# A change to a kernel

A Trainium2 kernel in raw Bass. Each change is traced through the code before it is run; then its result is given, and at the end why.

## The inputs

From the reference program:

~~~python
D_MODEL = 1024
BATCH = 1
SEQ = 256
DEPTH = 4
N_MIXERS = 3
EPS = 1e-6
SB_HEAD_DIM = 64
SB_HEADS = D_MODEL // SB_HEAD_DIM
Q_BLOCK = 128
CHUNK = 128
SG_WIDTH = D_MODEL
SG_GROUPS = 8
SG_HEAD_DIM = SG_WIDTH // SG_GROUPS
SSM_GROUP = 16
SSM_GROUPS = D_MODEL // SSM_GROUP
SSM_STATE = 64
DT_MIN = 1e-3
DT_MAX = 1e-1
D_FF = 2816
CONV_K = 3
N_A = (DEPTH + 2) // 3
N_B = (DEPTH + 1) // 3
N_C = DEPTH // 3
DEPTH_2 = 1
GRID_W = 64
CTX_LEN = 256
ROPE_THETA = 10000.0
V_HEAD_DIM = 128
QK_NOPE_DIM = 128
QK_ROPE_DIM = 64
Q_LORA_RANK = 256
KV_LORA_RANK = 256
MLA_HEADS = D_MODEL // (2 * V_HEAD_DIM)
MLA_WIDTH = MLA_HEADS * V_HEAD_DIM
QK_HEAD_DIM = QK_NOPE_DIM + QK_ROPE_DIM
HGRN_KEY_DIM = 128
HGRN_VAL_DIM = 128
HGRN_HEADS = D_MODEL // (2 * HGRN_VAL_DIM)
HGRN_WIDTH = HGRN_HEADS * HGRN_KEY_DIM
CHUNK_2 = 64
MIX_WIDTH = MLA_WIDTH + HGRN_HEADS * HGRN_VAL_DIM
IN_COLS = sum(IN_SIZES)
D_FF_2 = -(-8 * D_MODEL // (3 * 256)) * 256
_drawn_inputs = setup_inputs
def setup_inputs(seed=0):
    out = dict(first_inputs(seed))
    for name, value in second_inputs(seed + 1).items():
        if name != "x":
            out[name + "_2"] = value
    return out
def setup_inputs(seed=0):
    import zlib
    import numpy as np
    out = dict(_drawn_inputs(seed))
    spreads = {}
    factors = {'sg_norm_g': 2.915,
     'ssm_lam_re': 8.0,
     'ssm_log_dt': 2.725,
     'ssm_b_re': 3.581,
     'ssm_b_im': 3.573,
     'ssm_c_re': 3.613,
     'ssm_c_im': 3.474,
     'ffn_conv_b': 4.426,
     'ctx_2': 4.007,
     'g_norm_mix_2': 3.686,
     'g_norm_ffn_2': 3.736,
     'g_q_norm_2': 8.0,
     'w_uq_2': 2.977,
     'g_kv_norm_2': 8.0,
     'lb_fwd_2': 7.446,
     'lb_bwd_2': 8.0,
     'g_hgrn_norm_2': 8.0}
    for name, (base, spread) in spreads.items():
        noise = np.random.default_rng([zlib.crc32(name.encode()), seed]).standard_normal(out[name].shape)
        drawn = base * np.exp(spread * noise) if base else spread * noise
        out[name] = __import__('jax').numpy.asarray(drawn.astype(out[name].dtype))
    for name, factor in factors.items():
        out[name] = (out[name] * factor).astype(out[name].dtype)
    return out
~~~

## The kernel

This version passes the check below. Parts that the changes do not touch are left out, as marked.

~~~python
from contextlib import ExitStack
import numpy as np
import concourse.bass as bass
from concourse import mybir
F32 = mybir.dt.float32
R32 = mybir.dt.float32r
BF16 = mybir.dt.bfloat16
ALU = mybir.AluOpType
ACT = mybir.ActivationFunctionType
AX = mybir.AxisListType
P = 128
T = 256
D = 1024
KT = D // P
EPS = 1e-6
UNIT = 2048
RING = 3
FF = 2816
FT = FF // P
HEADS = 16
PLAN = [("qkv", 12), ("wo", 4), ("ffn", 33), ("sg", 8), ("wo", 4), ("ffn", 33), ("ssm", 4),
        ("mod", 8), ("glu", 8), ("ffn", 33), ("qkv", 12), ("wo", 4), ("ffn", 33),
        ("in2", 14), ("wo", 4), ("ffn", 33)]
STARTS = [sum(n for _, n in PLAN[:i]) for i in range(len(PLAN) + 1)]
UNITS = STARTS[-1]
MODS = (STARTS[7], 8),
ATT0, ATT1 = STARTS[0], STARTS[10]
LATE = tuple(range(8, 16)) + (16,) + tuple(range(8))
def split_index(u):
    return u - sum(min(max(u - m, 0), n) for m, n in MODS)
def unit_of(s):
    for m, n in MODS:
        if s >= m:
            s += n
    return s
def is_mod(u):
    return any(m <= u < m + n for m, n in MODS)
def parts(n, cut):
    return [(i, min(i + 2, n)) for i in range(0, n, 2)] if cut else [(0, n)]
def step5(s):
    return s % 2, s // 2
def quarters(d):
    first, second, whole = slice(0, CH // 2), slice(CH // 2, CH), slice(0, CH)
    return ((first, whole), (second, second)) if d == 0 else ((first, first), (second, whole))
def vector_columns():
    at, n = {}, 0
    for name, k in (("norm_g", 4 * 2 * KT), ("final_norm_g", KT), ("sg_norm_g", KT), ("ssm_d", KT),
                    ("conv", 4 * 2 * FT * 4), ("b_mod", 6 * KT), ("g_mix", KT), ("g_ffn", KT),
                    ("g_q", 2), ("g_kv", 2), ("lb_fwd", 8), ("lb_bwd", 8), ("g_on", 1),
                    ("g_final", KT), ("c", 2 * KT), ("eps", 1),
                    ("lam_re", 32), ("lam_im", 32), ("log_dt", 32)):
        at[name] = n
        n += k
    return at, n
VC, NVEC = vector_columns()
GAINS = VC["sg_norm_g"]
CI, CNU, CNO, CON, CMK, CTR, CRT, CTB, CRO = 0, 128, 256, 384, 512, 640, 768, 832, 896
NCST = 960
QHEADS = 4
NOPE, ROPE = 128, 64
CH = 64
IN0 = STARTS[13]
RAW_USED = (IN0 + 6, IN0 + 7)
ITEMS, OUT0 = IN0 + 8, IN0 + 14
class Tally:
    def __init__(self):
        self.u = 0
        self.s = 0
        self.pp = 0
        self.norm = 0
        self.op = 0
        self.up = 0
        self.hid = 0
        self.acc = 0
        self.att = 0
        self.xn = 0
# ... lines 77 to 82 stand in the diff
        def sb(name, shape, dt=F32):
            return ctx.enter_context(nc.sbuf_tensor(name, shape, dt))
        def sem(name):
            return ctx.enter_context(nc.semaphore(name))
        raw = sb("raw", [P, RING, UNIT])
        whi = sb("whi", [P, RING, UNIT], R32)
        wlo = sb("wlo", [P, RING, UNIT], R32)
        XH = sb("XH", [P, KT, 2 * T], R32)
        XL = sb("XL", [P, KT, 2 * T], R32)
        HH = sb("HH", [P, 2, T], R32)
        HL = sb("HL", [P, 2, T], R32)
        XT = sb("XT", [P, KT, T])
        AR = sb("AR", [P, 20480])
        VEC = sb("VEC", [P, NVEC])
        CST = sb("CST", [P, NCST])
        MKB = sb("MKB", [P, P], BF16)
        IDB = sb("IDB", [P, P], BF16)
        ZB = sb("ZB", [P, 512], BF16)
        MODV = sb("MODV", [P, 6 * KT, 2])
        MODG = sb("MODG", [P, 2, KT, 2])
        SM = sb("SM", [P, 512])
        PS = ctx.enter_context(nc.psum_tensor("PS", [P, 8, 512], F32))
        def ar(off, *shape):
            n = int(np.prod(shape))
            v = AR[:, off:off + n]
            if len(shape) == 2:
                return v.rearrange("p (a b) -> p a b", b=shape[1])
            if len(shape) == 3:
                return v.rearrange("p (a b c) -> p a b c", b=shape[1], c=shape[2])
            return v
        ident, negU, negones, ones = (CST[:, o:o + P] for o in (CI, CNU, CNO, CON))
        tril = CST[:, CTR:CTR + P]
        rt = CST[:, CRT:CRT + 64]
        def vcol(name, i):
            return VEC[:, VC[name] + i:VC[name] + i + 1]
        SCP = SM[:, 256:512].rearrange("p (k s) -> p k s", s=32)
        MROW = AR[:, 2048:2560]
        CROW = AR[:, 0:D]
        CSS, CRMS, CINV = (AR[:, 1840 + 2 * i:1842 + 2 * i] for i in range(3))
        ML = AR[:, 2048:4096], AR[:, 4096:6144]
        UA = ar(0, 2, 2, T)
        DG = AR[:, 1024:1280]
        SQ = ar(2048, KT, T)
        CA = ar(4096, 2, 2, T)
        SG = ar(5120, 2, T)
        HID = ar(5632, 2, T)
        RMS = SM[:, 0:T]
        RSTD = SM[:, T:2 * T]
        RSTX = AR[:, 1280:1536]
        B0 = 6144
        XN = ar(B0, KT, T)
        GG, GX = ar(1536, KT, 2), AR[:, 1552:1560]
        R1, I1, R11, R2, I2, I12 = (AR[:, 1560 + 2 * i:1562 + 2 * i] for i in range(6))
        DG1 = AR[:, 1576:1832]
        RMSC, RCOL = SM[:, 248:250], SM[:, 250:252]
        QK = ar(B0, 2 * KT, T)
        V = ar(B0 + 4096, 2, D)
        ZC = ar(B0 + 6144, 2, 768)
        EX = ar(B0 + 7680, 2, 768)
        LN = ar(B0 + 9216, 2, 768)
        SP = ar(B0 + 10752, 2, 768)
        WB = ar(B0 + 12288, 2, 768)
        GV = ar(B0, 2, D)
        GU = ar(B0 + 2048, KT, T)
        GS = ar(B0 + 4096, KT, T)
        GW = ar(B0 + 6144, 8, P)
        GB = ar(B0 + 7168, 8, P)
        GJ = ar(B0 + 8192, 2, D)
        TC = ar(B0 + 12288, 32, 64)
        TS = ar(B0 + 10240, 32, 64)
        MG = ar(B0 + 4096, 32, 64)
        U5 = ar(B0 + 6144, KT, T)
        CRE = ar(B0 + 8192, 32, 32)
        CIM = ar(B0 + 9216, 32, 32)
        BX = [[ar(B0 + 2048 * (1 - ph) + 1024 * ri, KT, P) for ri in range(2)] for ph in range(2)]
        C2RE, C2IM = ar(4096, 32, 32), ar(5120, 32, 32)
        C2D = [ar(B0 + 7168 + 512 * i, 32, 16) for i in range(2)]
        SBC = ar(B0 + 2048, 32, 64)
        PHT = ar(4096, 32, 64)
        PHN = ar(2048, 32, 64)
# ... lines 163 to 212 left out
        names = ["const_in", "vec_in", "x_in", "sg_in", "s5_in", "w_hi", "w_lo", "w_used", "pp_taken",
# ... lines 214 to 228 left out
        S = {n: sem(n) for n in names}
# ... lines 230 to 232 left out
        def _(sp):
# ... lines 234 to 241 left out
            def load(u0, j, it=None):
# ... lines 243 to 245 left out
                if is_mod(before):
                    sp.wait_ge(S["w_used"], before + 1 + step)
                else:
                    sp.wait_ge(S["w_lo"], split_index(before) + 1 + step)
                    if before in RAW_USED:
                        sp.wait_ge(S["w_used"], before + 1)
# ... lines 252 to 292 left out
        def _(act):
            t = Tally()
            def split_hi(s, it=None):
# ... lines 296 to 298 left out
                if s >= RING:
                    act.wait_ge(S["w_used"], unit_of(s - RING) + 1 + RING * step)
# ... lines 301 to 305 left out
            def used(u, step=0):
                act.wait_ge(S["w_used"], u + 1 + step)
# ... lines 308 to 325 left out
            def norm(shift=None, at=0):
                rms()
                for k in range(KT):
                    act.wait_ge(S["xn_ready"], t.xn + 1)
                    t.xn += 1
                    if shift is None:
                        act.activation(XH[:, k, at:at + T], XN[:, k, :], ACT.Copy).then_inc(S["op_hi"], 1)
                    else:
                        sh = MODV[:, shift[0] + k, shift[1]:shift[1] + 1]
                        act.activation(XH[:, k, at:at + T], XN[:, k, :], ACT.Identity, bias=sh)\
# ... lines 336 to 346 left out
            def scales():
                ahead(t.u)
                act.wait_ge(S["col_sum"], t.free + 1)
                act.activation(RMSC, PS[:, 6, 0:2], ACT.Sqrt, bias=vcol("eps", 0), scale=1.0 / D)\
                    .then_inc(S["rmsc_ready"], 1)
                t.free += 1
                if t.free == 8:
# ... lines 354 to 380 left out
            def ffn(layer, conv=True, aside=None, tail=None, then=None):
                u0, q0, up0, hid0 = t.u, t.pp, t.up, t.hid
                def up(j, it=None):
# ... lines 384 to 395 left out
                    else:
                        act.wait_ge(S["w_used"], u + 1 + 3 * k)
                        act.activation(SG[:, j % 2, :], PS[:, 4 + (q0 + j) % 2, T:2 * T], ACT.Silu)\
                            .then_inc(S["silu_ready"], 1)
                def hidden(h, it=None):
                    k = 0 if it is None else it
                    act.wait_ge(S["hid_ready"] if conv else S["pp_taken"], (up0 if conv else q0) + 2 * h + 2 + 2 * k)
                    if h > 0:
                        act.wait_ge(S["w_used"], u0 + 2 + 3 * h + 3 * k)
                    act.activation(HH[:, :, :], HID, ACT.Copy).then_inc(S["hh_ready"], 1)
                if conv:
                    scales()
# ... lines 408 to 449 left out
            def attention(i):
                scales()
# ... lines 452 to 457 left out
                act.wait_ge(S["rcol_ready"], t.free)
# ... lines 459 to 489 left out
            def gating(i):
                scales()
                act.wait_ge(S["rcol_ready"], t.free)
# ... lines 493 to 540 left out
            def state_space(i):
                scales()
# ... lines 543 to 769 left out
        def _(dve):
# ... lines 771 to 781 left out
            def used(u):
                dve.wait_ge(S["w_used"], u + 1)
# ... lines 784 to 791 left out
            def norm(g, src=XT, shift=None, at=0):
                rstd()
                for k in range(KT + 1):
# ... lines 795 to 797 left out
                    if k >= 1:
                        m = k - 1
                        if shift is None:
                            low(XL[:, m, at:at + T], XN[:, m, :], XH[:, m, at:at + T], t.op + k)
                        else:
                            dve.wait_ge(S["op_hi"], t.op + k)
                            sh = MODV[:, shift[0] + m, shift[1]:shift[1] + 1]
                            dve.scalar_tensor_tensor(XL[:, m, at:at + T], XN[:, m, :], sh,
                                                     XH[:, m, at:at + T].bitcast(F32), ALU.add, ALU.subtract)\
# ... lines 807 to 812 left out
            def scales():
                ahead(t.u)
                dve.wait_ge(S["rmsc_ready"], t.free + 1)
                dve.reciprocal(RCOL, RMSC).then_inc(S["rcol_ready"], 1)
                dve.wait_ge(S["rcol_ready"], t.free + 1)
# ... lines 818 to 820 left out
                if t.free == 7:
                    dve.wait_ge(S["ctx_rms"], 1)
                    dve.reciprocal(CINV, CRMS).then_inc(S["ctx_inv"], 1)
                dve.wait_ge(S["row_sum"], t.free + 1)
                dve.tensor_copy(RSTD, PS[:, 6, T:2 * T]).then_inc(S["rstd_row"], 1)
                dve.wait_ge(S["rstd_row"], t.free + 1)
                t.free += 1
                if t.free == 8:
# ... lines 829 to 943 left out
            def ffn(layer, conv=True, aside=None, then=None):
                u0, q0, up0, hid0 = t.u, t.pp, t.up, t.hid
                def take(j, it=None):
# ... lines 947 to 949 left out
                    dve.wait_ge(S["w_used"], u + 1 + 3 * k)
# ... lines 951 to 982 left out
                if conv:
                    scales()
# ... lines 985 to 1039 left out
            def attention(i):
                scales()
# ... lines 1042 to 1100 left out
            def gating(i):
                scales()
# ... lines 1103 to 1159 left out
            def state_space(i):
                scales()
# ... lines 1162 to 1242 left out
                dve.wait_ge(S["w_used"], sum(MODS[0]))
# ... lines 1244 to 1265 left out
            def last_mixer():
# ... lines 1267 to 1308 left out
                def context_sums(d, part):
# ... lines 1310 to 1312 left out
                    for h in (2 * part, 2 * part + 1):
                        for half in range(2):
                            lo = P * ((1 - half) if d == 0 else half)
                            first = lo + P - 1 if d == 0 else lo
                            before = first + 1 if d == 0 else first - 1
# ... lines 1318 to 1335 left out
                def differences(d):
                    b = CB[d].rearrange("p h (c t) -> p (h c) t", t=CH)
                    mid, end = (CH // 2, 0) if d else (CH // 2 - 1, CH - 1)
                    for tt, at in ((GL[d][:, 1], mid), (GL[d][:, 0], end)):
                        ins = dve.tensor_tensor(tt.rearrange("p h (c t) -> p (h c) t", t=CH), b,
                                                b[:, :, at:at + 1].broadcast_to([P, 16, CH]), ALU.subtract)
                        if at == mid:
# ... lines 1343 to 1426 left out
                def masked(d):
                    a4 = PS[:, 2 + 2 * d:4 + 2 * d, :].rearrange("p b (h q) -> p b h q", h=4)
                    for e in (1 - d, d):
# ... lines 1430 to 1433 left out
                        for rows, cols in quarters(d):
                            rr = slice(r.start + rows.start, r.start + rows.stop)
                            cc = slice(r.start + cols.start, r.start + cols.stop)
                            ins = dve.tensor_tensor(
                                ATS[d][rr, :, :, cc], a4[rr, :, :, cc],
                                mask[rows, cols].unsqueeze(1).unsqueeze(1).broadcast_to([CH // 2, 2, 4, cols.stop - cols.start]),
# ... lines 1440 to 1473 left out
                for mp in range(4):
                    ahead(t.u)
                    used(t.u)
                    for m in (2 * mp, 2 * mp + 1):
                        b = PS[:, 4 + t.pp % 2, (m % 2) * T:(m % 2 + 1) * T]
                        ins = dve.scalar_tensor_tensor(XT[:, m, :], b, MODV[:, 2 * KT + m, 0:1], XT[:, m, :],
                                                       ALU.mult, ALU.add)
                    ins.then_inc(S["pp_taken"], 1)
                    t.u += 1
                    t.pp += 1
            dve.memset(ZB[:, :], 0.0).then_inc(S["setup"], 1)
            dve.wait_ge(S["const_in"], 16)
            dve.tensor_copy(IDB[:, :], ident).then_inc(S["setup"], 1)
            dve.tensor_copy(MKB[:, :], CST[:, CMK:CMK + P]).then_inc(S["setup"], 1)
            dve.wait_ge(S["gain_in"], 16)
            for k in range(KT):
                if k == 4:
                    split_lo(0)
                    t.s += 1
                fresh_low(0, k)
            t.op += KT
            dve.wait_ge(S["vec_in"], 16)
            link(dve.tensor_scalar(LR, LR, -1e-4, None, ALU.min))
            link(dve.tensor_tensor(DEN, LR, LR, ALU.mult))
            link(dve.tensor_tensor(DENI, LI, LI, ALU.mult))
            link(dve.tensor_tensor(DEN, DEN, DENI, ALU.add))
            dve.reciprocal(DEN, DEN).then_inc(S["s5_den"], 1)
            attention(1)
            ffn(0, then=2)
            gating(3)
            ffn(1, then=4)
            state_space(5)
            ffn(2, then=6)
            attention(7)
            gains_twice()
            ffn(3, aside=context_operand)
            t.op += KT
            norm_twice()
            last_mixer()
            norm(mod_gain(1, 0), XT, (3 * KT, 0))
            ffn(0, conv=False)
            norm_stream("g_final")
        @block.tensor
        def _(pe):
            t = Tally()
            def product(dst, stat, mov, first, last, **kw):
                (sh, sl), (mh, ml) = stat, mov
                pe.matmul(dst, sh, mh, start=first, stop=False, **kw)
                pe.matmul(dst, sh, ml, start=False, stop=False, **kw)
                return pe.matmul(dst, sl, mh, start=False, stop=last, **kw)
            def w(slot, a, b):
                return whi[:, slot, a:b], wlo[:, slot, a:b]
            def x(k, a=0, b=T):
                return XH[:, k, a:b], XL[:, k, a:b]
            def modulation(g, bank):
                pe.wait_ge(w_loaded[t.u % RING], 16 * (t.u // RING + 1))
                for k in range(KT):
                    mm = pe.matmul(PS[32 * (g // 2):32 * (g // 2) + 32, bank, (g % 2) * 256:(g % 2) * 256 + 256],
                                   SCP[:, k, :], raw[:, t.u % RING, k * 256:(k + 1) * 256],
                                   start=(k == 0), stop=(k == KT - 1))
                mm.then_inc(S["w_used"], 1)
                t.u += 1
            def modulation_turned(n, bank):
                pe.wait_ge(S["mod_rows"], n + 1)
                rows = ident.rearrange("p (q r) -> p q r", r=32)[:, :, 0:2]
                for c in range(4):
                    mm = pe.matmul(PS[:, bank, 8 * c:8 * c + 8], MROW[:, c * P:(c + 1) * P], rows,
                                   start=True, stop=True)
                mm.then_inc(S["mod_sum"], 1)
            def fresh_bank():
                if t.pp >= 2:
                    pe.wait_ge(S["pp_taken"], t.pp - 1)
                t.pp += 1
                return 4 + (t.pp - 1) % 2
            def operand(first, k, per=1):
                if first and k % per == 0:
                    pe.wait_ge(S["op_lo"], t.op + k // per + 1)
            def unit_ready(u):
                pe.wait_ge(S["w_lo"], split_index(u) + 1)
                return split_index(u) % RING
# ... lines 1554 to 1559 stand in the diff
                        mm = product(PS[:, b, m * T:(m + 1) * T], w(slot, k * 256 + m * P, k * 256 + m * P + P),
                                     x(k, at, at + T), k == 0, k == KT - 1)
                        scale_sums(scales, m, k)
                mm.then_inc(S["w_used"], 1)
                t.u += 1
# ... lines 1565 to 1570 stand in the diff
                        mm = product(PS[:, b, c * 256:(c + 1) * 256], x(k, c * P, (c + 1) * P),
                                     w(slot, k * 256, (k + 1) * 256), k == 0, k == KT - 1)
# ... lines 1573 to 1587 stand in the diff
                                       start=True, stop=True)
                    mm.then_inc(S["row_sum"], 1)
                    t.free += 1
                if (unit, m, k, t.free) == (1, 1, 5, 8):
                    pe.wait_ge(S["ctx_diag"], 1)
                    for c in range(2):
                        mm = pe.matmul(PS[:, 6, c * P:(c + 1) * P], ones, DG[:, c * P:(c + 1) * P], start=True, stop=True)
                    mm.then_inc(S["ctx_row"], 1)
            def sums(mp):
                pe.wait_ge(S["sq_ready"], 4 * t.norm + mp + 1)
                for k in (2 * mp, 2 * mp + 1):
                    mm = pe.matmul(PS[:, 6, 0:T], ones, SQ[:, k, :], start=(k == 0), stop=(k == KT - 1))
                if mp == 3:
                    mm.then_inc(S["norm_sum"], 1)
                    t.norm += 1
            def sums_twice():
                kw = dict(skip_group_check=True)
                pe.wait_ge(S["gains2"], 1)
                pe.matmul(PS[:, 6, :], ZB[:, 0:P], ZB[:, :], start=True, stop=False, **kw)
                for mp in range(4):
                    pe.wait_ge(S["sq_ready"], 4 * t.norm + mp + 1)
                    for k in (2 * mp, 2 * mp + 1):
                        for c in range(2):
                            mm = pe.matmul(PS[:, 6, c:4:2], SQ[:, k, c * P:(c + 1) * P], GG[:, k, :],
                                           start=False, stop=(k == KT - 1), **kw)
                mm.then_inc(S["norm_sum"], 1)
                t.norm += 1
                for n, (dg, row) in enumerate(((DG, PS[:, 6, T:2 * T]), (DG1, PS[:, 7, 0:T]))):
                    pe.wait_ge(S["row_diag"], n + 1)
                    for c in range(2):
                        mm = pe.matmul(row[:, c * P:(c + 1) * P], ones, dg[:, c * P:(c + 1) * P], start=True, stop=True, **kw)
                    mm.then_inc(S["row_twice"], 1)
            def begin(ks, per, at):
                if ks[0] == 0:
                    t.bank = fresh_bank()
                    pe.matmul(PS[:, t.bank, :], ZB[:, 0:P], ZB[:, :], start=True, stop=False, skip_group_check=True)
                slot = unit_ready(t.u)
                for m in range(2):
                    for k in ks:
                        operand(m == 0, k, per)
                        mm = product(PS[:, t.bank, m * T:(m + 1) * T], w(slot, k * 256 + m * P, k * 256 + m * P + P),
                                     x(k, at, at + T), False, k == KT - 1, skip_group_check=True)
                if ks[-1] == KT - 1:
                    mm.then_inc(S["w_used"], 1)
                    t.u += 1
            def residual(per):
                for mp in range(4):
                    if mp == 0 and per == 2:
                        begin(range(6), per, T)
                        begin(range(6, KT), per, T)
                    else:
                        features(mp == 0, per, T)
                t.op += KT // per
            def ffn(aside=None, free=True, then=True):
                u0, q0, hid0 = t.u, t.pp, t.hid
                def up(j, it=None):
                    k = 0 if it is None else it
                    u = u0 + 2 + 3 * (j // 2 - 1) + j % 2 if j >= 2 else u0 + j
                    if q0 + j >= 2:
                        pe.wait_ge(S["pp_taken"], q0 + j - 1 + 2 * k)
                    pe.wait_ge(S["w_lo"], split_index(u) + 1 + 3 * k)
                    slot = split_index(u) % RING
                    for m in range(2):
                        for kt in range(KT):
                            operand(it is None and j == 0 and m == 0, kt)
                            mm = product(PS[:, 4 + (q0 + j) % 2, m * T:(m + 1) * T],
                                         w(slot, kt * 256 + m * P, kt * 256 + m * P + P),
                                         x(kt), kt == 0, kt == KT - 1)
                            if free and it is None:
                                scale_sums(j, m, kt)
                    mm.then_inc(S["w_used"], 1)
                def down(h, it=None, last=False):
                    k = 0 if it is None else it
                    u = u0 + 4 + 3 * h
                    if last:
                        u = u0 + 3 * FT // 2 - 1
                    pe.wait_ge(S["hl_ready"], hid0 + h + 1 + k)
                    pe.wait_ge(S["w_lo"], split_index(u) + 1 + 3 * k)
                    slot = split_index(u) % RING
                    for m in range(KT):
                        for i in range(2):
                            mm = product(PS[:, m // 2, (m % 2) * T:(m % 2 + 1) * T],
                                         w(slot, i * D + m * P, i * D + m * P + P),
                                         (HH[:, i, :], HL[:, i, :]), False, last and i == 1,
                                         skip_group_check=True)
                        if last and m in (1, 3, 5):
                            mm.then_inc(S["acc_ready"], 1)
                    mm.then_inc(S["w_used"], 1)
                if t.acc:
                    pe.wait_ge(S["acc_taken"], t.acc)
                for b in range(4):
                    pe.matmul(PS[:, b, :], ZB[:, 0:P], ZB[:, :], start=True, stop=False, skip_group_check=True)
# ... lines 1680 to 1696 left out
            def attention():
                for n in range(8):
                    features(n == 0, scales=n)
# ... lines 1700 to 1704 left out
                kw = dict(skip_group_check=True)
                for p in range(10):
                    if p < 8:
# ... lines 1708 to 1714 left out
                        for first, last, queries in ((0, P, slice(0, T)), (P, T, slice(P, T))):
                            for i in range(2):
                                rows = slice(64 * i, 64 * i + 64)
                                o = 2 * first
                                mm = pe.matmul(PS[:, 2 * r + i, o:o + T - first], QK[rows, KT + p, first:last],
                                               QK[rows, p, queries], start=False, stop=True, **kw)
# ... lines 1721 to 1745 left out
            def gating():
                for n in range(4):
                    tokens(n == 0, scales=n)
# ... lines 1749 to 1763 left out
            def last_mixer():
# ... lines 1765 to 1771 left out
                def unit(kind, first=False):
                    b = pair()
                    slot = unit_ready(t.u)
                    if kind == "tokens":
                        for blk in range(4):
                            for k in range(KT):
                                mm = product(PS[:, b + blk // 2, (blk % 2) * 256:(blk % 2) * 256 + 256],
                                             x(k, blk * P, (blk + 1) * P), w(slot, k * 256, (k + 1) * 256),
                                             k == 0, k == KT - 1)
                    else:
                        n = 2 * T if kind == "both" else T
                        for m in range(2):
                            dst = PS[:, b + m, :] if kind == "both" else PS[:, b, m * T:(m + 1) * T]
                            for k in range(KT):
                                operand(first and m == 0, k)
                                mm = product(dst, w(slot, k * 256 + m * P, k * 256 + m * P + P), x(k, 0, n),
                                             k == 0, k == KT - 1)
                    mm.then_inc(S["w_used"], 1)
# ... lines 1790 to 1795 left out
                unit("both", True)
                t.op += KT
                unit("one")
                csum(0, 512)
                unit("both")
                csum(1, T)
                unit("both")
                for i in range(2):
                    unit("both")
                b = pair()
                slot = unit_ready(t.u)
                for k in range(KT):
                    product(PS[0:64, b, :], w(slot, 64 * k, 64 * k + 64), x(k, 0, 512), k == 0, k == KT - 1)
# ... lines 1809 to 1811 left out
                for h in range(QHEADS):
                    for part, rows in ((0, P), (1, 64)):
                        for k in range(2):
                            c = 512 + 768 * k + (P * h if part == 0 else 512 + 64 * h)
                            mm = pe.matmul(PS[0:rows, 2 * part + h // 2, (h % 2) * T:(h % 2 + 1) * T],
                                           rw[:, c:c + rows], CQ[:, k, :], start=(k == 0), stop=(k == 1))
                mm.then_inc(S["w_used"], 1)
# ... lines 1819 to 1821 left out
                for i in range(4):
# ... lines 1823 to 1832 left out
                    mm.then_inc(S["kv_part"] if i < 3 else S["w_used"], 1)
# ... lines 1834 to 1870 left out
                for i in range(10):
                    item(i)
                    if i < 8:
                        if i % 2 == 0:
                            b = pair()
                            slot = unit_ready(t.u)
                        for k in range(KT):
                            m = i % 2
                            mm = product(PS[:, b, m * T:(m + 1) * T], w(slot, k * 256 + m * P, k * 256 + m * P + P), x(k),
                                         k == 0, k == KT - 1)
                        if i % 2:
                            mm.then_inc(S["w_used"], 1)
                            t.u += 1
                unit("tokens")
# ... lines 1885 to 1892 left out
                unit("tokens")
# ... lines 1894 to 1904 left out
                kw = dict(skip_group_check=True)
                for b in range(2):
                    pe.matmul(PS[:, b, :], ZB[:, 0:P], ZB[:, :], start=True, stop=False, **kw)
                def scores(d):
                    pe.wait_ge(S["qk_ready"], d + 1)
                    for c in range(4):
                        e = 64 * (c % 2)
                        for h in range(4):
                            for rows, cols in quarters(d):
                                mm = pe.matmul(
                                    PS[e + rows.start:e + rows.stop, 2 + 2 * d + c // 2,
                                       h * P + e + cols.start:h * P + e + cols.stop],
                                    KA[d][:, h, CH * c + rows.start:CH * c + rows.stop],
# ... lines 1918 to 1965 left out
                for part in range(2):
                    for n in range(2):
                        b = 4 + (t.pp + n) % 2
                        slot = unit_ready(t.u + n)
                        if part == 0:
                            pe.matmul(PS[:, b, :], ZB[:, 0:P], ZB[:, :], start=True, stop=False, **kw)
                        for k in range(4 * part, 4 * part + 4):
                            if part and n == 0 and k % 2 == 0:
                                pe.wait_ge(S["op_lo"], t.op + k // 2)
                            for m in range(2):
                                mm = product(PS[:, b, m * T:(m + 1) * T], w(slot, k * 256 + m * P, k * 256 + m * P + P),
                                             x(k), False, k == KT - 1, **kw)
                        if part:
                            mm.then_inc(S["w_used"], 1)
# ... lines 1980 to 2001 left out
            def direct():
                for k in range(KT):
                    for ri, cm in enumerate((CRE, CIM)):
                        for q in range(4):
                            mm = pe.matmul(PS[32 * q:32 * q + 32, 7, 32 * k:32 * k + 32], XB[0][ri][:, 4 * k + q, :],
                                           cm[:, 4 * k + q, :], start=(ri == 0), stop=(ri == 1), skip_group_check=True)
                mm.then_inc(S["s5_k0"], 1)
            def state_space():
                for n in range(4):
                    features(n == 0, scales=n)
# ... lines 2012 to 2020 left out
                def inputs(b):
                    if b:
                        pe.wait_ge(S["bu_mult"], 2 * b)
                    for kk in range(2):
                        k = 2 * b + kk
                        for ri in range(2):
                            o = 256 * ri + 128 * kk
                            for ph in range(2):
                                for q in range(4):
                                    rows = slice(32 * q, 32 * q + 32)
                                    mm = pe.matmul(PS[:, q, o:o + 128], BX[1 - ph][ri][rows, k, :], U5[rows, k, ph:T:2],
                                                   start=(ph == 0), stop=(ph == 1), skip_group_check=True)
                    mm.then_inc(S["bu_ready"], 1)
                def outputs(s):
# ... lines 2035 to 2037 left out
                    kw = dict(skip_group_check=True)
                    if c == 0:
                        if b >= 2:
                            pe.wait_ge(S["y5_sum"], b - 1)
                        pe.matmul(bank, ZB[:, 0:P], ZB[:, :], start=True, stop=False, **kw)
# ... lines 2043 to 2076 left out
                for mp in range(4):
                    if mp:
                        features(at=T)
                    if mp == 0:
                        modulation_turned(0, 7)
                    features(at=T)
# ... lines 2083 to 2095 left out
            ffn(free=False, then=False)
# ... lines 2097 to 2229 left out
def kernel(**inputs):
# ... lines 2231 to 2249 left out
    rows = lambda w: w.reshape(-1, P, w.shape[1]).transpose(1, 0, 2).reshape(P, -1)
# ... lines 2251 to 2253 left out
    stream += [col(256, 256), col(0, 256), col(2112, 512), col(2624, 512),
               _np.concatenate([rows(win[:, 512:576]), rows(uq)], axis=1)[None], rows(ukv)[None],
# ... lines 2256 to 2309 left out
~~~

## The check

Each version is built for the chip and then run in the instruction-level simulator with its race detector on. The run must end, and the outputs must be finite and agree with the reference within bounds. A version can fail by a data race, a semaphore race, a deadlock, NaN or inf, wrong values, a read of memory that it has not written, or a refusal by the build. The simulator fills memory that was never written with NaN and refuses most reads of bytes that still belong to an earlier tile.

## Change 1, to the kernel above

~~~diff
--- before.py
+++ after.py
@@ -77,6 +77,7 @@
         self.normed = 0
         self.wide = 0
         self.free = 0
+        self.rows = 0, 3
         self.bank = 0
 def program(nc, wst, mst, crow, vec, cst, xin, sgw, sgb, sbc, ctxin, ropes, out):
     with ExitStack() as ctx:
@@ -1554,6 +1555,17 @@
             def features(first=False, per=1, at=0, scales=None):
                 b = fresh_bank()
                 slot = unit_ready(t.u)
+                if first and scales == 0:
+                    pe.matmul(PS[:, b, :], ZB[:, 0:P], ZB[:, :], start=True, stop=False, skip_group_check=True)
+                    for k in range(KT):
+                        operand(True, k, per)
+                        for m in range(2):
+                            mm = product(PS[:, b, m * T:(m + 1) * T], w(slot, k * 256 + m * P, k * 256 + m * P + P),
+                                         x(k, at, at + T), False, k == KT - 1, skip_group_check=True)
+                    mm.then_inc(S["w_used"], 1)
+                    scale_sums(0, 1, 3, (1, 0))
+                    t.u += 1
+                    return
                 for m in range(2):
                     for k in range(KT):
                         operand(first and m == 0, k, per)
@@ -1565,6 +1577,17 @@
             def tokens(first=False, scales=None):
                 b = fresh_bank()
                 slot = unit_ready(t.u)
+                if first:
+                    pe.matmul(PS[:, b, :], ZB[:, 0:P], ZB[:, :], start=True, stop=False, skip_group_check=True)
+                    for k in range(KT):
+                        operand(True, k)
+                        for c in range(2):
+                            mm = product(PS[:, b, c * 256:(c + 1) * 256], x(k, c * P, (c + 1) * P),
+                                         w(slot, k * 256, (k + 1) * 256), False, k == KT - 1, skip_group_check=True)
+                    mm.then_inc(S["w_used"], 1)
+                    scale_sums(0, 1, 3, (1, 0))
+                    t.u += 1
+                    return
                 for c in range(2):
                     for k in range(KT):
                         operand(first and c == 0, k)
@@ -1573,15 +1596,16 @@
                         scale_sums(scales, c, k)
                 mm.then_inc(S["w_used"], 1)
                 t.u += 1
-            def scale_sums(unit, m, k):
+            def scale_sums(unit, m, k, rows=(0, 3)):
                 if (unit, m, k) == (0, 1, 3):
+                    t.rows = rows
                     pe.wait_ge(S["square_sum"], t.free + 1)
                     for c in range(2):
                         for i in range(2):
                             mm = pe.matmul(PS[:, 6, c:c + 1], SQ[:, i, c * P:(c + 1) * P], ones[:, 0:1],
                                            start=(i == 0), stop=(i == 1))
                     mm.then_inc(S["col_sum"], 1)
-                if (unit, m, k) == (1, 0, 3):
+                if (unit, m, k) == (1, *t.rows):
                     pe.wait_ge(S["diag_ready"], t.free + 1)
                     for c in range(2):
                         mm = pe.matmul(PS[:, 6, T + c * P:T + (c + 1) * P], ones, DG[:, c * P:(c + 1) * P],
~~~

### Trace

1. Hunks in diff order.
   - `Tally` gains `self.rows = 0, 3`, a Python tuple in each engine's tally.
   - `features` gains a branch for `first and scales == 0`. It zeroes bank `b` through `ZB`, runs `k` outermost with `start=False`, increments `w_used`, then calls `scale_sums(0, 1, 3, (1, 0))`.
   - `tokens` gains the same branch under `first`, with columns `c * 256`.
   - `scale_sums` gains `rows`. It stores it at unit 0, and the diagonal product fires at `(1, *t.rows)` instead of `(1, 0, 3)`. Bank 6 and semaphores `square_sum`, `col_sum`, `diag_ready`, `row_sum` are involved.

2. Which calls enter the branches? `attention` and `state_space` call `features(n == 0, scales=n)`, so n=0 enters and n≥1 keeps the old loop. `residual` calls `features(mp == 0, per, T)` with `scales=None`, and `None == 0` is false. `gating` calls `tokens(n == 0, scales=n)`, so n=0 enters. The last mixer's `unit("tokens")` is a different function. No printed call enters unintended.

3. Arithmetic of the interleaved groups. Bank 4 or 5 has 512 fp32 columns, and both halves share all quadrants. A second `start=True` in that bank would clear the first half's bits. Here only the `ZB` product has `start=True`: its output `PS[:, b, :]` is 128 by 512, it writes 0 and sets every bit. The Trainium skill's PSUM page says a matmul without the first flag adds where the bit is set. First trip k=0: m=0 adds three terms into 0:256, m=1 into 256:512. Middle k=4 and last k=7 likewise, `stop` at k=7. Each half gets 8 times 3 terms, as before. For `tokens`, c=0 and c=1 cover 0:256 and 256:512 with `x(k, c * P, (c + 1) * P)` stationary and 256 weight columns moving, as in the old body. Values stay the same up to rounding.

4. Legality of the zero product: `ZB[:, 0:P]` and `ZB[:, :]` are bf16, 128 stationary columns and 512 moving, exactly one bank out. `begin` and `ffn` print the identical statement with `skip_group_check=True`. The operands in the branch are the same float32r slices. Nothing here exceeds a limit.

5. Is `ZB` written before its new first read? Attention's first unit has t.pp=0, so `fresh_bank` does not wait. `unit_ready(0)` waits `w_lo` ≥ 1. On the vector queue the printed order is `dve.memset(ZB...)`, the `IDB` and `MKB` copies, the fresh low parts for k=0..3, then `split_lo(0)`. Its body is left out, but its name and `unit_ready`'s wait pair it with `w_lo`. The memset therefore stands several vector instructions ahead of the increment, and that queue is strict FIFO with increments fired on completion. A wait on `setup` in the omitted PE lines may also exist but is not needed for this argument. On this argument the memset is covered by a later vector instruction's increment.

6. The zero product precedes `operand`, so it no longer has `op_lo` in front. Can bank `b` still be under a read? With old t.pp = n, `fresh_bank` waits `pp_taken` ≥ n-1, covering uses 0..n-2, and the bank's last use is n-2. Every later first unit (gating, state space, attention 7) follows a convolution ffn, whose `up` uses `4 + (q0 + j) % 2` under the same count and writes with no further wait than `pp_taken` and `w_lo`. At n=0 no pp use exists; the opening PE lines are left out.

7. `op_lo` counts. `operand(True, k, per)` waits t.op + k//per + 1 at each k divisible by `per`. For per=1 that is t.op+1 at k=0, t.op+8 at k=7, the same eight waits as the old m=0 pass. m=1 at k reads XH and XL already awaited. t.op is advanced elsewhere, unchanged. The new loop merely uses each operand twice as it arrives.

8. `w_used` of unit 0. The last `mm` is k=7, m=1 (or c=1), last in program order. Matmuls complete in order, so the one increment covers both halves and slot reads. It fires before the column sums; the old code put them at m=1, k=3, ahead of it. Could a reader treat `w_used` of unit 0 as proof that `SQ` was read? `SQ` is `AR[2048:4096]`, sharing bytes with `PHN`, `ML` and `MROW`. ACT's `scales` waits `col_sum`; DVE's `scales` waits `row_sum` before going on. Both `state_space` bodies shown open with `scales()`, so their later writes there are ordered. What the Pool queue writes there, and behind which wait, is left out.

9. Column sums: `scale_sums(0, 1, 3, (1, 0))` matches `(0, 1, 3)`, sets `t.rows = (1, 0)`, waits `square_sum` ≥ t.free+1 and increments `col_sum` once. It runs once per phase because the branch returns before the old loop.

10. Diagonal part. In unit 1 the old loop calls with (1, m, k): m=0, k=0..7 none equals (1, 1, 0). At m=1, k=0 it matches and waits `diag_ready` ≥ t.free+1. Then `row_sum` rises and t.free goes up. m=1, k=1..7 no match. Exactly one firing. Does a stale `t.rows` reach ffn? A freed ffn calls `scale_sums(j, m, kt)`; at (0, 1, 3) the default resets `t.rows = (0, 3)`, so (1, 0, 3) fires as before. Unfreed ffn never calls it.

11. The context product needs `(1, 1, 5)` with t.free 8. The order is attention 1, ffn 2, gating 3, ffn 4, state space 5, ffn 6, attention 7, ffn 8, so it falls in ffn, with rows (0, 3). That phase is unchanged.

12. Cycle check. PE after unit 0 waits `square_sum`, then `fresh_bank`, `w_lo` of unit 1, then `diag_ready`. ACT's `scales` runs `ahead(t.u)` and then waits `col_sum`; any split needing `w_used` of unit 0 is already satisfied, as PE raises it without waiting on either scale chain. DVE needs `rmsc_ready`, then makes `rcol_ready`, and the diagonal follows. Unit 1's split still had to come before the diagonal in the old code, since it fired inside unit 1. The later trigger adds only products of the already loaded unit. If the squares themselves depended on `w_used`, having it earlier helps. The graph stays acyclic on printed lines.

13. Bank 6. Column sums write 0:2; ACT reads them before `rmsc_ready`; the diagonal product, behind `diag_ready`, writes 256:512; DVE copies after `row_sum`. Diagonal against ACT's read is ordered through `rmsc_ready`, `rcol_ready` and the diagonal, whose multiply is left out. The order is the old one, and `DG` stays live until `row_sum`, which DVE awaits.

14. Weighing: no printed line yields wrong sums, a cycle or an illegal operand. The riskiest new access is the `ZB` read ahead of `op_lo` in the first attention, closed by `pe.wait_ge(S["w_lo"], split_index(u) + 1)` behind the earlier memset. Second is the later `SQ` read against unseen Pool writes. The forecast is that the version passes.

Verdict before the run: it passes the check (chance of passing: 85 in 100).

### Result

The version passed the check. It also gave the right result on a Trainium2 chip.

## Why change 1 passed

A near version deadlocked:

~~~text
DeadlockException: Deadlock detected!
simulate(): machine quiescent with 53 timeline(s) still parked — deadlock:
  core 0 I-11885: parked on SemWait { wait: SyncWait { sync_type: semaphore, id: 124, ant_name: Some("square"), wait_mode: sem_ge_imm, wait_value: Some(10), wait_reg: None }, receive_overhead_ns: 35 }
  core 0 I-12136: parked on SemWait { wait: SyncWait { sync_type: semaphore, id: 106, ant_name: Some("w_lo"), wait_mode: sem_ge_reg, wait_value: None, wait_reg: Some("SP_tmp_116") }, receive_overhead_ns: 0 }
[cut]
~~~

From that version to this one:

~~~diff
--- before.py
+++ after.py
@@ -78,4 +78,5 @@
         self.wide = 0
         self.free = 0
+        self.rows = 0, 3
         self.bank = 0
 def program(nc, wst, mst, crow, vec, cst, xin, sgw, sgb, sbc, ctxin, ropes, out):
@@ -1563,5 +1564,5 @@
                                          x(k, at, at + T), False, k == KT - 1, skip_group_check=True)
                     mm.then_inc(S["w_used"], 1)
-                    scale_sums(0, 1, 3)
+                    scale_sums(0, 1, 3, (1, 0))
                     t.u += 1
                     return
@@ -1585,5 +1586,5 @@
                                          w(slot, k * 256, (k + 1) * 256), False, k == KT - 1, skip_group_check=True)
                     mm.then_inc(S["w_used"], 1)
-                    scale_sums(0, 1, 3)
+                    scale_sums(0, 1, 3, (1, 0))
                     t.u += 1
                     return
@@ -1596,6 +1597,7 @@
                 mm.then_inc(S["w_used"], 1)
                 t.u += 1
-            def scale_sums(unit, m, k):
+            def scale_sums(unit, m, k, rows=(0, 3)):
                 if (unit, m, k) == (0, 1, 3):
+                    t.rows = rows
                     pe.wait_ge(S["square_sum"], t.free + 1)
                     for c in range(2):
@@ -1604,5 +1606,5 @@
                                            start=(i == 0), stop=(i == 1))
                     mm.then_inc(S["col_sum"], 1)
-                if (unit, m, k) == ((1, 0, 3) if t.free % 2 else (1, 1, 0)):
+                if (unit, m, k) == (1, *t.rows):
                     pe.wait_ge(S["diag_ready"], t.free + 1)
                     for c in range(2):
~~~

The easiest place to break was the trigger of the diagonal product. Mixers now fire it at `(1, 1, 0)`, convolution ffns still at `(1, 0, 3)`, and every freed phase must fire it exactly once. `scale_sums` stores the place at unit 0 with `t.rows = rows`, and `(unit, m, k) == (1, *t.rows)` cannot change when `t.free += 1` runs. The ffn's default call resets it to `(0, 3)`.

The near version tested `((1, 0, 3) if t.free % 2 else (1, 1, 0))`. In the first ffn `t.free` is 1, so `(1, 0, 3)` fires and raises it to 2. Later in the same unit the test has become `(1, 1, 0)` and fires again, now waiting `diag_ready` ≥ 3. That value belongs to gating's `scales`, which lies behind this ffn, so TensorE stops before unit 1's `w_used`. This follows from the code. The message prints waits on `square` ≥ 10 and on `w_lo`, likely downstream of that stop; the `diag_ready` wait is not among the printed lines. Mixers escaped, because there `t.free` turned odd only after `(1, 0, 3)` had passed.

The interleaved halves hold because only the `ZB` product has `start=True`. A product without it adds where the bit is set, as the Trainium skill's PSUM page states.

The trace in hindsight. The forecast was right. Step 10 decided it: one firing per mixer, and `t.rows` reset to `(0, 3)` in a freed ffn. It did not name the danger of a test that changes with `t.free` inside one unit, but its enumeration closes it. Step 3 closed the accumulation risk.

Step 6 is false in saying that `up` writes "with no further wait than `pp_taken` and `w_lo`". For `j == 0` and `m == 0`, `operand` also waits `op_lo` before the first product. The bank argument still holds through `pp_taken`.

Steps 5, 8, 12 and 13 leaned on left-out lines: the `split_lo` body, Pool writes, the squares' producer and the diagonal's multiply. The simulator pass and the correct chip result support these for the runs made.

To carry over. When a trigger position is chosen by state that the triggered block itself changes, step through every later call in the same unit and check that it cannot match a second time. Do this for each phase kind that shares the helper.
